# A change to a kernel

A Trainium2 kernel in raw Bass. Each change is traced through the code before it is run; then its result is given, and at the end why.

## The inputs

From the reference program:

~~~python
D_MODEL = 1024
BATCH = 1
SEQ = 512
DEPTH = 1
DA_HEADS = 8
DA_DH = 64
DA_QK = DA_HEADS * 2 * DA_DH
DA_V = DA_HEADS * 2 * DA_DH
DA_QBLOCK = 128
ROPE_THETA = 10000.0
GDN_HEADS = 8
GDN_DK = 128
GDN_DV = 128
GDN_QK = GDN_HEADS * GDN_DK
GDN_VW = GDN_HEADS * GDN_DV
GDN_CONV_DIM = 2 * GDN_QK + GDN_VW
CONV_K = 5
GDN_CHUNK = 64
N_EXPERTS = 16
EXPERT_FF = 2048
CAP_FACTOR = 2
NORM_EPS = 1e-6
IN_WIDTH = 2 * DA_QK + DA_V + GDN_CONV_DIM + GDN_VW + 4 * GDN_HEADS + 2 * D_MODEL
CHUNK = 64
BAND_PREV = 8
BAND = (BAND_PREV + 1) * CHUNK
REL_CLIP = 256
N_REL = REL_CLIP + CHUNK
W_A = D_MODEL // 2
HEAD_A = 64
H_A = W_A // HEAD_A
W_B = D_MODEL // 2
HEAD_B = 64
H_B = W_B // HEAD_B
DECAY_LORA = 64
A_LORA = 64
GATE_LORA = 128
D_FF = 4 * D_MODEL
ATT_COLS = 3 * W_A
RWKV_COLS = 3 * W_B + DECAY_LORA + A_LORA + GATE_LORA
GATE_COLS = 2 * D_MODEL
IN_COLS = ATT_COLS + RWKV_COLS + GATE_COLS
RMS_EPS = 1e-6
GN_EPS = HEAD_B * 1e-5
NEG_INF = -1e30
def setup_inputs(seed=0):
    out = dict(first_inputs(seed))
    for name, value in second_inputs(seed + 1).items():
        if name != "x":
            out[name + "_2"] = value
    return out
def setup_inputs(seed=0):
    import zlib
    import numpy as np
    out = dict(_drawn_inputs(seed))
    spreads = {}
    factors = {'gdn_norm_w': 3.597,
     'lambda_q1': 3.628,
     'lambda_k1': 8.0,
     'subln_w': 2.994,
     'norm2_w': 2.814,
     'lambda_k2': 2.856}
    for name, (base, spread) in spreads.items():
        noise = np.random.default_rng([zlib.crc32(name.encode()), seed]).standard_normal(out[name].shape)
        drawn = base * np.exp(spread * noise) if base else spread * noise
        out[name] = __import__('jax').numpy.asarray(drawn.astype(out[name].dtype))
    for name, factor in factors.items():
        out[name] = (out[name] * factor).astype(out[name].dtype)
    return out
~~~

## The kernel

This version passes the check below. Parts that the changes do not touch are left out, as marked.

~~~python
import math
from contextlib import ExitStack
import numpy as np
import concourse.bass as bass
from concourse import mybir
F32 = mybir.dt.float32
F32R = mybir.dt.float32r
ALU = mybir.AluOpType
ACT = mybir.ActivationFunctionType
AX = mybir.AxisListType
P = 128
T = 512
TC = T // P
D = 1024
DC = D // P
# ... lines 16 to 18 left out
HG = 4
# ... lines 20 to 94 left out
CHAINS = (
# ... lines 96 to 104 left out
    "n1_lo 8, n3_lo 8, n4_lo 8",
    "w_high 48, w2_high 65",
# ... lines 107 to 116 stand in the diff
    "at_scores 32, iv_step0 62, mo_used 192, iv_step3 31",
    "at_turned 32, iv_wide0 8, mo_turned 8",
# ... lines 119 to 134 left out
    "zn_sum 8, g_gate 2",
# ... lines 136 to 161 stand in the diff
    "sc_first0 4, t_tok 12",
    "sc_first1 4, t_ends_exp 3",
# ... lines 164 to 170 stand in the diff
    "prepared 4, b_negmax 16, iv_sel2 1",
# ... lines 172 to 219 left out
    "z_silu 8, mg_hi 8, pn1_u 4",
# ... lines 221 to 227 stand in the diff
    _words = _chain.replace(",", "").split()
# ... lines 229 to 236 left out
M_X = (M_SMALL + 1846) // 8 * 8
M_HT = M_X + TC * D
M_RING = M_HT + DC * T
SLOT = DC * 256
SLOTS = 3
M_HI = M_RING + 2 * SLOT
M_DYN = M_HI + 2 * SLOT
M_RSB = M_DYN + 29696
M_SIG = M_RSB + 512
M_LOW = M_SIG + 512
M_END = M_LOW + DC * T
def build_program(nc, a):
    ctx = ExitStack()
    with ctx:
        sbuf_at = (nc.sbuf_base + 127) // 128 * 128
        S = nc.alloc_sbuf_tensor_at("S", [P, M_LOW], F32, offset=sbuf_at)
        LOW = nc.alloc_sbuf_tensor_at("LOW", [P, M_END - M_LOW], F32, offset=sbuf_at + 4 * M_LOW)
        PS = ctx.enter_context(nc.psum_tensor("PS", [P, 8, 512], F32))
        sems = {}
        def sem(name):
            first = CHAIN_OF.get(name, (name, 0))[0]
            if first not in sems:
                sems[first] = ctx.enter_context(nc.semaphore(first))
            return sems[first]
        def count(name, value):
            return sem(name), value + CHAIN_OF.get(name, (name, 0))[1]
        def at(off, *shape):
            n = 1
            for s in shape:
                n *= s
            v = S[:, off:off + n] if off < M_LOW else LOW[:, off - M_LOW:off - M_LOW + n]
            if len(shape) == 2:
                v = v.rearrange("p (a b) -> p a b", a=shape[0])
            elif len(shape) == 3:
                v = v.rearrange("p (a b c) -> p a b c", a=shape[0], b=shape[1])
            return v
# ... lines 273 to 290 left out
        def spread(col, n):
            return col.unsqueeze(2).to_broadcast([P, col.shape[1], n])
        def every(m, k):
            return m.unsqueeze(1).to_broadcast([P, k, m.shape[1]])
        def grid(v, k):
            return v.rearrange("p (a b) -> p a b", a=k)
        ident, ones = const("ident"), const("ones")
        X = at(M_X, TC, D)
        RSB = at(M_RSB, T)
        HT = at(M_HT, DC, T)
        WH = [at(M_HI + s * SLOT, DC, 256) for s in range(2)]
        eps = small(1)
        ss = small(TC)
        lnv = small(TC)
        rs = small(TC)
        diag = small(TC, P)
        warm, eps2 = small(1), small(1)
# ... lines 308 to 327 left out
        rnorm = small(8, TC)
        rnorm_l = small(8, TC)
# ... lines 330 to 347 left out
        for gr in range(2):
# ... lines 349 to 369 left out
        def r32(v):
            first = M_LOW if v.tensor.name == LOW.name else 0
            g, o = divmod(first + v.offset - M_HT, SLOT)
            if g not in r_blocks:
                r_blocks[g] = nc.alloc_sbuf_tensor_at(f"r_block{g}", [P, SLOT], F32R, offset=sbuf_at + 4 * (M_HT + g * SLOT))
            return bass.AP(r_blocks[g][:, 0:1].tensor, o, [[SLOT, P]] + [list(d) for d in v.ap[1:]])
# ... lines 376 to 402 left out
        def parts_of(name):
            high = at(M_HI + turn_of[name] % 2 * SLOT, 4, T) if name[0] in ("v", "o") else WH[turn_of[name] % 2]
# ... lines 405 to 408 left out
            act.activation(warm, eps, ACT.Ln).then_inc(sem(tag + "_ln"), 1)
# ... lines 410 to 416 left out
                               accum_out=ss[:, tc:tc + 1]).then_inc(sem(tag + "_sq"), 1)
            act.wait_ge(*count(tag + "_sq", TC))
            act.activation(lnv, ss, ACT.Ln, bias=eps, scale=1.0 / D).then_inc(sem(tag + "_ln"), 1)
            act.wait_ge(*count(tag + "_ln", 2))
            act.activation(rs, lnv, ACT.Exp, scale=-0.5).then_inc(sem(tag + "_r"), 1)
# ... lines 422 to 426 left out
            act.activation(warm, eps, ACT.Ln).then_inc(sem("n1_ln"), 1)
# ... lines 428 to 435 left out
            act.activation(lnv, ss, ACT.Ln, bias=eps, scale=1.0 / D).then_inc(sem("n1_ln"), 1)
            act.wait_ge(*count("n1_ln", 2))
            act.activation(rs, lnv, ACT.Exp, scale=-0.5).then_inc(sem("n1_r"), 1)
# ... lines 439 to 445 left out
                        mm.then_inc(sem("n1_tp"), 1)
# ... lines 447 to 482 left out
        def keep_busy(pe, bank, n, width=256):
            for _ in range(n):
                pe.matmul(PS[:, bank, 0:width], ident, const("mask4")[:, 0:width], start=True, stop=True)
# ... lines 486 to 492 left out
        def split_tile(pe, out, w, off, low, arrive=None):
            high_w, low_w = w
            for dc in range(DC):
                if arrive:
                    pe.wait_ge(*count(arrive, dc + 1))
                wh, wl = (r32(v[:, dc, off:off + P]) for v in (high_w, low_w))
                pe.matmul(out, wh, r32(HT[:, dc, :]), start=(dc == 0), stop=False)
                pe.matmul(out, wh, r32(low[:, dc, :]), start=False, stop=False)
                mm = pe.matmul(out, wl, r32(HT[:, dc, :]), start=False, stop=(dc == DC - 1))
            return mm
        def split_tile_from(pe, out, w, off, high, low):
            high_w, low_w = w
            for dc in range(DC):
                wh, wl = (r32(v[:, dc, off:off + P]) for v in (high_w, low_w))
# ... lines 507 to 535 left out
        oss = at(A0 + 6320, TC, 8)
        oln = at(A0 + 6352, TC, 8)
        ors = at(A0 + 6384, TC, 8)
# ... lines 539 to 545 left out
        A_SCALE = 64 ** -0.5
# ... lines 547 to 623 left out
                        .then_inc(sem("ab_turned"), 1)
# ... lines 625 to 649 left out
            act.activation(tmp16b, tmp16, ACT.Exp, scale=-1.0).then_inc(sem("ab_exp"), 1)
# ... lines 651 to 653 left out
        def attention_act(act):
# ... lines 655 to 666 left out
                mm.then_inc(sem("qk_rot"), 1)
# ... lines 668 to 674 left out
                    act.activation(ABR[0:64, :], PS[0:64, 3, :], ACT.Copy).then_inc(sem("ab_raw"), 1)
# ... lines 676 to 683 left out
            act.activation(NEG_EG, GC, ACT.Exp).then_inc(sem("ab_decays"), 1)
            act.activation(GL, GLAST, ACT.Exp).then_inc(sem("ab_decays"), 1)
            act.wait_ge(*count("ab_kd", 2))
            act.activation(KD, KD, ACT.Exp).then_inc(sem("ab_decays"), 1)
            def exps(i):
# ... lines 689 to 691 left out
                for t in range(2):
                    act.activation(pr[:, i % 2, t, :], PS[:, 2 * (i % 2) + t, :], ACT.Exp,
                                   bias=nmx[:, i % 4, t:t + 1], scale=A_SCALE,
                                   accum_out=sums[:, i, t:t + 1]).then_inc(sem("at_exp"), 1)
            def copy_turned(i):
# ... lines 697 to 699 left out
                act.activation(pT[:, i % 2, :], PS[:, 4 + i % 2, :], ACT.Copy).then_inc(sem("at_pt"), 1)
            def squares(h):
# ... lines 702 to 704 left out
                for tc in range(TC):
                    mm = act.activation(osq[:, tc, :], OA[:, tc, h * P:(h + 1) * P], ACT.Square, accum_out=oss[:, tc, h:h + 1])
                mm.then_inc(sem("an_sq"), 1)
            for s in range(A_STEPS + 2):
                if s < A_STEPS:
                    exps(s)
                if s == 1:
                    act.wait_ge(*count("ab_turned", 1))
                    act.activation(GCT[0:64, :], PS[0:64, 4, 192:320], ACT.Copy).then_inc(sem("ab_rows"), 1)
                if s >= 2:
# ... lines 715 to 726 stand in the diff
                act.wait_ge(*count("an_turned", h + 1))
                act.activation(OT[:, h, :], PS[:, 4 + h % 2, :], ACT.Copy, scale=sub_scaled).then_inc(sem("an_ot"), 1)
        def prepare_dve(dve):
            dve.memset(eps, EPS).then_inc(sem("eps_set"), 1)
            dve.memset(eps2, EPS * EPS).then_inc(sem("eps_set"), 1)
        def lambda_dve(dve):
# ... lines 733 to 741 left out
            dve.tensor_reduce(lam_e, lam_p, AX.X, ALU.add).then_inc(sem("lam_sum"), 1)
        def attention_dve(dve):
            def sine(p):
                dve.wait_ge(*count("qk_rot", p + 1))
# ... lines 746 to 791 left out
            def maxima(i):
                b = 2 * (i % 2)
                dve.wait_ge(*count("at_scores", i + 1))
                dve.tensor_reduce(mx[:, i % 4, :], PS[:, b:b + 2, :], AX.X, ALU.max).then_inc(sem("at_max"), 1)
# ... lines 796 to 798 left out
            def mix(i):
                dve.wait_ge(*count("at_exp", 2 * (i + 1)))
                dve.reciprocal(rcp[:, i, :], sums[:, i, :]).then_inc(sem("at_rcp"), 1)
# ... lines 802 to 814 left out
            for s in range(A_STEPS + 2):
# ... lines 816 to 818 left out
                    maxima(s)
# ... lines 820 to 825 stand in the diff
                dve.tensor_tensor(o, o, spread(ors[:, :, h], P), ALU.mult).then_inc(sem("an_scaled"), 1)
        RAW = at(M_DYN, 12, T)
        TOK = at(M_DYN + 6144, 12, T)
# ... lines 829 to 832 left out
        BACK = (7, 6, 5, 4, 0, 1, 2, 3)
# ... lines 834 to 845 left out
        def block_of(c):
            return slice(c * P, (c + 1) * P)
# ... lines 848 to 1101 left out
        def turn_back_pe(pe, gr, places):
            for i in places:
                pe.wait_ge(*count("gn_scaled", 8 * gr + i + 1))
# ... lines 1105 to 1109 left out
                for c in range(TC):
                    mm = pe.transpose(PS[:, 4 + i % 2, block_of(c)], TOK[:, BACK[i], block_of(c)], ident)
# ... lines 1112 to 1117 left out
        def group_act(act, gr):
            def tanh(gi):
                act.wait_ge(*count("gc_tap", 4 * (gi + 1)))
                if gi >= 2:
                    act.wait_ge(*count("gc_silu", gi - 1))
                act.activation(TH[:, gi % 2, :], ACC[:, gi % 2, :], ACT.Tanh).then_inc(sem("gc_tanh"), 1)
            def turn_back(i):
                act.wait_ge(*count("gn_turned", 8 * gr + i + 1))
                act.activation(RAW[:, BACK[i], :], PS[:, 4 + i % 2, :], ACT.Copy).then_inc(sem("gn_back"), 1)
            for j in range(12):
                gi = 12 * gr + j
                if j % 2 == 0 and gi not in (0, 12):
# ... lines 1130 to 1135 stand in the diff
                    act.wait_ge(*count("gc_silu", gi - 1))
# ... lines 1137 to 1139 left out
                        act.wait_ge(*count(f"sc_state{d}", 3))
# ... lines 1141 to 1150 stand in the diff
                for d, hl in {6: ((0, 0),), 7: ((0, 1), (0, 2)), 8: ((0, 3),), 9: ((1, 0), (1, 1)), 10: ((1, 2), (1, 3))}.get(j, ()):
                    act.wait_ge(*count("gd_neg", 2 * gr + d + 1))
                    for c in range(TC):
# ... lines 1154 to 1162 stand in the diff
            for i in range(HG, 2 * HG):
                turn_back(i)
        def group_dve(dve, gr):
            def sum_squares(j):
                n = 8 * gr + j
                dve.wait_ge(*count("gn_sq", n + 1))
                dve.tensor_reduce(rnorm[:, j, :], grid(SQ[:, j % 2, :], TC), AX.X, ALU.add).then_inc(sem("gn_ss"), 1)
            def silu(j):
                n = 12 * gr + j
# ... lines 1172 to 1177 stand in the diff
                if j == 11:
# ... lines 1179 to 1188 left out
                if 1 <= j < 11:
# ... lines 1190 to 1195 stand in the diff
                    if n:
                        dve.wait_ge(*count("gc_tap", 4 * gi + n))
                    dve.scalar_tensor_tensor(ACC[:, gi % 2, :], PB[:, gi % 2, tap:tap + T], w, ACC[:, gi % 2, :],
# ... lines 1199 to 1210 stand in the diff
        def group_pool(pool, gr):
            if gr:
                split_pool(pool, ("g", gr, 1))
            for j in range(8):
# ... lines 1215 to 1218 left out
                if n >= 2:
                    pool.wait_ge(*count("gn_ss", n - 1))
                pool.tensor_tensor(SQ[:, j % 2, :], TOK[:, j, :], TOK[:, j, :], ALU.mult).then_inc(sem("gn_sq"), 1)
# ... lines 1222 to 1327 left out
                pool.tensor_tensor(t, t, spread(rnorm[:, j, :], P), ALU.mult).then_inc(sem("gn_scaled"), 1)
# ... lines 1329 to 1435 left out
                        dve.tensor_copy(q["S"], PS[:, 4 * d + 3, :]).then_inc(sem(f"sc_state{d}"), 1)
                        continue
                    dve.tensor_tensor(grid(q["S"], HG), grid(q["S"], HG), beta_col(GL, d, c, gr), ALU.mult)\
                        .then_inc(sem(f"sc_faded{d}"), 1)
                    dve.wait_ge(*count(f"sc_faded{d}", 2 * gr + s))
                    dve.tensor_tensor(q["S"], q["S"], PS[:, 4 * d + 3, :], ALU.add).then_inc(sem(f"sc_state{d}"), 1)
# ... lines 1442 to 1502 left out
                act.activation(ZT[:, h % 2, :], ZS[:, h % 2, :], ACT.Tanh, scale=0.5).then_inc(sem("z_tanh"), 1)
# ... lines 1504 to 1540 left out
                .then_inc(sem("og_low"), 1)
# ... lines 1542 to 1638 left out
            act.activation(warm, eps, ACT.Ln).then_inc(sem("n2_ln"), 1)
# ... lines 1640 to 1645 left out
            act.activation(lnv, ss, ACT.Ln, bias=eps, scale=1.0 / D).then_inc(sem("n2_ln"), 1)
            act.wait_ge(*count("n2_ln", 2))
            act.activation(rs, lnv, ACT.Exp, scale=-0.5).then_inc(sem("n2_r"), 1)
# ... lines 1649 to 1684 left out
                    dve.scalar_tensor_tensor(xs, PS[:, 4 * half + tc, :], 0.5, xs, ALU.mult, ALU.add).then_inc(sem("x1_done"), 1)
# ... lines 1686 to 1847 left out
            mm.then_inc(sem("ro_turned"), 1)
# ... lines 1849 to 1852 left out
            mm.then_inc(sem("ro_turned"), 1)
# ... lines 1854 to 2029 left out
                        act.activation(ETH, PS[:, 2 + g, :], ACT.Tanh, scale=0.5).then_inc(sem("mo_tanh"), 1)
# ... lines 2031 to 2038 left out
                            .then_inc(sem("mo_he"), 1)
# ... lines 2040 to 2045 left out
                                       PS[c * CAP:(c + 1) * CAP, 6 + half, :], ACT.Copy).then_inc(sem("mo_y"), 1)
# ... lines 2047 to 2153 left out
            act.activation(lnv3, lnv3, ACT.Ln, bias=eps2, scale=1.0 / D).then_inc(sem("n3_ln"), 1)
            act.wait_ge(*count("n3_ln", 1))
            act.activation(rs, lnv3, ACT.Exp, scale=-0.5).then_inc(sem("n3_r"), 1)
# ... lines 2157 to 2211 left out
        for hf in range(2):
# ... lines 2213 to 2224 left out
        turn2 = {n: k for k, n in enumerate(splits2)}
# ... lines 2226 to 2228 left out
        turn_full2 = {n: k for k, n in enumerate(full2)}
# ... lines 2230 to 2234 left out
        def after2(name):
            k = turn2[name] + 1
            return splits2[k] if k < len(splits2) else None
        def split2_act(act, name):
# ... lines 2239 to 2241 left out
                act.wait_ge(*count(done, value))
# ... lines 2243 to 2248 stand in the diff
                for tc in range(2 * name[1], 2 * name[1] + 2):
                    weighted_rows_pool(pool, tc)
            pool.wait_ge(*count("w2_high", turn2[name] + 1))
# ... lines 2252 to 2256 left out
        def await_split2(pe, name):
            pe.wait_ge(*count("w2_low", turn2[name] + 1))
        def parts2(name):
            high = at(M_HI + turn_full2[name] % 2 * SLOT, 4, T) if name[0] in ("v", "o") else high2(name)
            return high, slot2(name)
# ... lines 2262 to 2264 left out
        x2_dram = nc.dram_tensor("x_between", (P, TC * D), F32, kind="Internal").ap()
# ... lines 2266 to 2381 left out
                act.activation(V2[:, tc, :], PS[:, 4 + tc, :], ACT.Copy, scale=rs[:, tc:tc + 1]).then_inc(sem("b_v_done"), 1)
# ... lines 2383 to 2405 left out
                    act.activation(EG2_OUT[j], PS[:, 7, :], ACT.Copy).then_inc(sem("eg2_done"), 1)
# ... lines 2407 to 2530 left out
                        .then_inc(sem("r_gates"), 1)
# ... lines 2532 to 2635 left out
                dve.tensor_tensor(f, PS[:, i % 4, :], RSB, ALU.mult).then_inc(sem("r_copied"), 1)
# ... lines 2637 to 2670 left out
        gm, gv, gl_ = small(32), small(32), small(32)
        s_gneps = small(1)
# ... lines 2673 to 2943 left out
        def rout_pe(pe):
# ... lines 2945 to 2949 left out
            for m in range(4):
# ... lines 2951 to 2954 left out
                for tc in range(TC):
# ... lines 2956 to 2973 stand in the diff
            rstd = grid(gv, TC)
            for half in range(2):
                c, n = slice(256 * half, 256 * half + 256), TC + 2 * half
# ... lines 2977 to 2986 left out
            for m in range(4):
                dve.wait_ge(*count("g_ybt", m + 1))
# ... lines 2989 to 2994 stand in the diff
            s = slice(tc * P, (tc + 1) * P)
# ... lines 2996 to 3001 left out
        def half_tile(pe, k, m, j):
            out, parts, (high, low) = PS[:, 2 * m + j, :], parts2(("m", k, m)), ((YAH, YAT), (YBT, YBL))[m]
            for dc in range(4):
                wh, wl = (r32(v[:, dc, P * j:P * j + P]) for v in parts)
                pe.matmul(out, wh, r32(high[:, dc, :]), start=(dc == 0), stop=False)
                pe.matmul(out, wh, r32(low[:, dc, :]), start=False, stop=False)
                mm = pe.matmul(out, wl, r32(high[:, dc, :]), start=False, stop=(dc == 3))
            return mm
        def first_merge_pe(pe):
            pe.wait_ge(*count("y_lo", 4))
            await_split2(pe, ("m", 0, 0))
            for j in range(2):
                half_tile(pe, 0, 0, j).then_inc(sem("m2_proj"), 1)
        def merge2_pe(pe):
            for k, m in MERGE2[1:]:
                if (k, m) == (0, 1):
                    pe.wait_ge(*count("g_ybl", 4))
                await_split2(pe, ("m", k, m))
# ... lines 3020 to 3031 left out
            for j in range(4):
                half, kh = divmod(j, 2)
                await_split2(pe, ("o", j))
                if j == 1:
                    pe.wait_ge(*count("m2_lo", DC))
                for tc in range(TC):
                    if j == 0:
                        pe.wait_ge(*count("m2_done", 13 + tc))
                    out2_tile(pe, PS[:, 4 * half + tc, :], parts2(("o", j)), kh, tc).then_inc(sem("o2_proj"), 1)
        def merge2_act(act):
# ... lines 3042 to 3044 left out
            for k in range(4):
                for m in (2, 3):
                    for name in ahead.get((k, m), ()):
                        split2_act(act, name)
                    for j in range(2):
                        g, gate = 8 * (m - 2) + 2 * k + j, MG_T[:, 2 * (m - 2) + j, :]
                        act.wait_ge(*count("m2_scaled", 4 * k + 2 * (m - 2) + j + 1))
                        act.activation(gate, gate, ACT.Tanh, scale=0.5, bias=s_gbh[:, g:g + 1]).then_inc(sem("m2_tanh"), 1)
            for j in range(1, 4):
# ... lines 3054 to 3060 stand in the diff
                        .then_inc(sem("o2_copied"), 1)
# ... lines 3062 to 3068 stand in the diff
                for m in range(2):
# ... lines 3070 to 3087 left out
                for j in range(2):
# ... lines 3089 to 3092 left out
                    dve.tensor_copy(r32(MT[:, n, :]), MG_N2[:, j, :]).then_inc(sem("m2_hi"), 1)
                    dve.wait_ge(*count("m2_hi", n + 1))
# ... lines 3095 to 3103 stand in the diff
        def post_square_act(act, tag, U, tc):
# ... lines 3105 to 3121 stand in the diff
        U1L = at(B2 + 8192, FH, T)
        RL = at(B2 + 25600, 2, T)
        UD = [at(B2 + (26624 + D * tc if tc < 3 else 21504), D) for tc in range(TC)]
        ROWF = at(B2 + 20480, D)
# ... lines 3126 to 3132 stand in the diff
                for dc in range(DC):
# ... lines 3134 to 3155 stand in the diff
                    wh, wl = parts2(("d", f // 2))
                    first, last = f % FH == 0, f % FH == FH - 1
                    for n in range(8):
                        tc, half = n // 2, n % 2
                        s = slice(512 * half, 512 * half + 512)
                        uh, ul = r32(U1H[:, f % FH, block_of(tc)]), r32(U1L[:, f % FH, block_of(tc)])
                        pe.matmul(PS[:, n, :], uh, r32(grid(wh.rearrange("p a b -> p (a b)"), 2)[:, f % 2, s]),
                                  start=first, stop=False)
                        pe.matmul(PS[:, n, :], uh, r32(wl[:, f % 2, s]), start=False, stop=False)
                        mm = pe.matmul(PS[:, n, :], ul, r32(grid(wh.rearrange("p a b -> p (a b)"), 2)[:, f % 2, s]),
# ... lines 3166 to 3194 stand in the diff
                        split2_act(act, after2(("u", t // 2)))
                for j in range(8 * hf, 8 * hf + 8):
                    if after2(("d", j)):
                        split2_act(act, after2(("d", j)))
                if hf == 0:
                    act.wait_ge(*count("dn_proj", 8))
# ... lines 3201 to 3221 stand in the diff
                if t == FH:
                    dve.wait_ge(*count("dn_proj", 8))
                r, hi = RL[:, t % 2, :], U1H[:, t % FH, :]
                dve.wait_ge(*count("up_proj", t + 1))
                if t >= 2:
                    dve.wait_ge(*count("up_lo", t - 1))
# ... lines 3228 to 3233 left out
                dve.tensor_tensor(r32(U1L[:, t % FH, :]), r, rounded(hi), ALU.subtract).then_inc(sem("up_lo"), 1)
            dve.wait_ge(*count("rowf_in", 16))
            dve.wait_ge(*count("dn_part", 8))
# ... lines 3237 to 3258 stand in the diff
            inverse2_pe(pe)
# ... lines 3260 to 3288 left out
        def block2_sp(sp):
            sp.wait_ge(*count("mo_used", 24 * PAIRS))
            for n, (src, shape, done, value) in enumerate(loads2):
# ... lines 3292 to 3295 left out
                if n == where2[("e", 0)]:
                    sp.wait_ge(*count("n3_lo", DC))
                    sp.wait_ge(*count("x2_done", TC))
                    sp.dma_start(x2_dram, S[:, M_X:M_X + TC * D]).then_inc(sem("x2_kept"), 16)
# ... lines 3300 to 3302 left out
                for j in range(3):
                    if n == where2[("r", j + 1)]:
                        o = B2 + (19968, 22016, 18432)[j]
                        sp.wait_ge(*count("eg2_done", 2 * j + 2))
# ... lines 3307 to 3309 left out
                if n == where2[("m", 0, 0)]:
# ... lines 3311 to 3314 left out
                    sp.dma_start(LNR.rearrange("p a b -> p (a b)"), a["rows"][3].unsqueeze(0).to_broadcast([P, D]))\
# ... lines 3316 to 3322 left out
                if n == where2[("o", 3)]:
                    sp.wait_ge(*count("m2_proj", 26))
                    sp.dma_start(S[:, M_X:M_X + TC * D], x2_dram).then_inc(sem("x2_back"), 16)
                    sp.dma_start(ROWM, a["rows"][1].unsqueeze(0).to_broadcast([P, D])).then_inc(sem("x2_back"), 16)
                if n == where2[("d", 0)]:
                    sp.wait_ge(*count("pn1_x", TC))
                    sp.dma_start(ROWF, a["rows"][2].unsqueeze(0).to_broadcast([P, D])).then_inc(sem("rowf_in"), 16)
                if n >= SLOTS:
# ... lines 3331 to 3340 stand in the diff
            first = list(where)
# ... lines 3342 to 3344 left out
            for tc in range(TC):
                sp.dma_start(X[:, tc, :], x_v[:, tc, :]).then_inc(sem(f"x_in{tc}"), 16)
# ... lines 3347 to 3355 left out
            for n, (src, done, value) in enumerate(loads):
# ... lines 3357 to 3475 left out
~~~

## The check

Each version is built for the chip and then run in the instruction-level simulator with its race detector on. The run must end, and the outputs must be finite and agree with the reference within bounds. A version can fail by a data race, a semaphore race, a deadlock, NaN or inf, wrong values, a read of memory that it has not written, or a refusal by the build. The simulator fills memory that was never written with NaN and refuses most reads of bytes that still belong to an earlier tile.

## Change 1, to the kernel above

~~~diff
--- before.py
+++ after.py
@@ -107,10 +107,10 @@
     "w_low 48, w2_low 65",
     "gct_out 32, ot_out 32, x2_kept 16, eg2_out 48, eg2_back 32",
     "ot_back 16, mo_once0 16, x2_back 32",
-    "x_back 16, mo_once1 16, stored 64",
+    "x_back 16, mo_once1 16, stored 80",
     "n1_tp 8, n2_tp 8, n3_tp 8, n4_tp 8",
     "qk_proj 16, iv_c32_0 16, ro_logits 1, iv_c32_3 8, up_proj 32",
-    "qk_rot 16, ab_turned 1, ro_turned 2, dn_proj 23",
+    "qk_rot 16, ab_turned 1, ro_turned 2, dn_proj 22",
     "v_proj 16, iv_c16_0 2, mo_gathered 18, eg2_proj 6",
     "ab_proj 2, b_qk 8, iv_c32_2 8, up_hi 32",
     "ab_cum 1, iv_rows0 16, mo_hturned 32, b_v 8, iv_c16_2 1, up_lo 32",
@@ -136,26 +136,27 @@
     "mg_proj 32, m2_proj 26",
     "out_proj 16, o2_proj 16",
     "n1_sq 4, wab_high 1, n2_sq 4, n3_sq 4, n4_sq 4",
-    "n1_ln 2, n2_ln 2, n3_ln 1, n4_ln 2",
-    "n1_r 1, ab_raw 1, n2_r 1, n3_r 1, n4_r 1",
+    "n1_ln 2, n2_ln 2, n3_ln 1, n4_ln 1",
+    "n1_r 1, ab_raw 1, n2_r 1, n3_r 1",
     "n1_ht 8, n2_first 4, n3_ht 8, n4_ht 8",
     "qk_raw 16, ab_rows 1, ro_exp 1, m2_tanh 16",
     "v_done 8, iv_asm0 20, mo_x 64, o2_copied 8",
     "lam_exp 1, iv_diag0 12, b_qk_done 8, iv_low2 5, pn2_ln 4",
-    "ab_exp 2, iv_lt0 2, mo_he 32, b_v_done 4, iv_asm2 10, pn2_r 2",
+    "ab_exp 2, iv_lt0 2, mo_he 32, b_v_done 4, iv_asm2 10",
     "ab_ln 2, iv_zero0 4, b_exp 32, iv_diag2 6",
     "ab_decays 3, iv_pt0 8, b_pt 16, iv_lt2 1",
-    "at_exp 64, iv_c32_1 16, mo_tanh 32, eg2_done 6, pn1_ln 2",
-    "at_pt 32, iv_c16_1 2, mo_y 32, pn1_r 1",
+    "at_exp 64, iv_c32_1 16, mo_tanh 32, eg2_done 6, pn1_ln 5",
+    "at_pt 32, iv_c16_1 2, mo_y 32",
     "an_sq 8, iv_rows1 16, mo_selt 16, pn1_sq 4",
     "an_ln 2, iv_step1 62, b_yat 4",
-    "an_r 1, iv_wide1 8, r_copied 14",
+    "iv_wide1 8, r_copied 14",
+    "an_r 1, gn_r 2, g_r 1, pn1_r 4, n4_r 1, pn2_r 4",
     "an_ot 8, f1_sq 4, up_relu 32",
     "gp_copied 24, f1_ln 2, dn_copied 8",
     "gc_tanh 24, f1_r 1, pn2_sq 4",
     "gt_copied 24, r_lora 2",
-    "gn_ln 2, r_gates 8",
-    "gn_r 2, t_sq 4",
+    "gn_ln 6, r_gates 8",
+    "t_sq 4",
     "gn_back 16, t_ln 4",
     "gd_eg 4, t_rn 4",
     "gd_decay 16, t_exps 12",
@@ -164,7 +165,7 @@
     "zn_sq 8, og_high 4, s_rhs_copied 4",
     "zn_ln 10, s_sa_copied 4, g_ybl 4",
     "zn_r 8, y_lo 4, g_sq 4",
-    "z_tanh 8, og_low 4, g_ln 3",
+    "z_tanh 8, og_low 4, g_ln 2",
     "mg_tanh 16, y_hi 1, g_ybt 4",
     "ext_set 3, b_masked 1",
     "eps_set 2, b_biased 16, iv_zero2 2",
@@ -221,7 +222,7 @@
     "z_og 8, mg_lo 8, pn1_x 4",
     "mg_done 16, up_sq 32",
     "mg_sum 8, ro_weights 1, ro_scaled 1, pn2_u 4",
-    "x1_done 8, pn2_x 4",
+    "x1_done 8, pn2_x 5",
 )
 CHAIN_OF = {}
 for _chain in CHAINS:
@@ -715,12 +716,10 @@
                     copy_turned(s - 2)
                 if s >= 9 and (s - 9) % TC == 0:
                     squares((s - 9) // TC)
-            act.activation(warm, eps, ACT.Ln).then_inc(sem("an_ln"), 1)
+            act.activation(warm, eps, ACT.Sqrt).then_inc(sem("an_ln"), 1)
             squares(AH - 1)
             act.wait_ge(*count("an_sq", AH))
-            act.activation(oln, oss, ACT.Ln, bias=eps, scale=1.0 / P).then_inc(sem("an_ln"), 1)
-            act.wait_ge(*count("an_ln", 2))
-            act.activation(ors, oln, ACT.Exp, scale=-0.5).then_inc(sem("an_r"), 1)
+            act.activation(oln, oss, ACT.Sqrt, bias=eps, scale=1.0 / P).then_inc(sem("an_ln"), 1)
             split_act(act, ("g", 0, 1))
             act.wait_ge(*count("prepared", 4))
             for h in range(AH):
@@ -820,6 +819,8 @@
                 if s >= 8 and (s - 8) % TC == 0:
                     output((s - 8) // TC)
             output(AH - 1)
+            dve.wait_ge(*count("an_ln", 2))
+            dve.reciprocal(ors, oln).then_inc(sem("an_r"), 1)
             dve.wait_ge(*count("an_r", 1))
             for h in range(AH):
                 o = OA[:, :, h * P:(h + 1) * P]
@@ -1130,6 +1131,10 @@
                     split_act(act, after(("g", gr, j // 2)))
                 if j >= 1:
                     tanh(gi - 1)
+                if j == 11:
+                    act.activation(warm, eps, ACT.Sqrt).then_inc(sem("gn_ln"), 1)
+                    act.wait_ge(*count("gn_ss", 8 * (gr + 1)))
+                    act.activation(rnorm_l, rnorm, ACT.Sqrt, bias=eps).then_inc(sem("gn_ln"), 1)
                 act.wait_ge(*count("gp_pad", gi + 1))
                 tile = 8 * (j // 4) + HG * gr + j % 4
                 if gi >= 2:
@@ -1141,10 +1146,8 @@
                 act.activation(ACC[:, gi % 2, :], PB[:, gi % 2, 2:2 + T], ACT.Copy, scale=half_conv[:, 5 * tile + 2:5 * tile + 3])\
                     .then_inc(sem("gp_copied"), 1)
                 if j == 11:
-                    act.wait_ge(*count("gn_ss", 8 * (gr + 1)))
-                    act.activation(rnorm_l, rnorm, ACT.Ln, bias=eps).then_inc(sem("gn_ln"), 1)
-                    act.wait_ge(*count("gn_ln", gr + 1))
-                    act.activation(rnorm, rnorm_l, ACT.Exp, scale=-0.5).then_inc(sem("gn_r"), 1)
+                    act.wait_ge(*count("gn_ln", 3 * gr + 1))
+                    act.activation(warm, eps, ACT.Tanh).then_inc(sem("gn_ln"), 1)
                 if j >= 2:
                     act.wait_ge(*count("gt_turned", gi - 1))
                     act.activation(TOK[:, j - 2, :], PS[:, 2 + (gi - 2) % 2, :], ACT.Copy).then_inc(sem("gt_copied"), 1)
@@ -1154,9 +1157,9 @@
                         e = DE[d][:, hl, block_of(c)]
                         mm = act.activation(e, e, ACT.Exp, bias=NGC[:, d, c, HG * gr + hl:HG * gr + hl + 1])
                     mm.then_inc(sem("gd_decay"), 1)
-            tanh(12 * gr + 11)
             for i in range(HG):
                 turn_back(i)
+            tanh(12 * gr + 11)
             for i in range(2):
                 act.wait_ge(*count("gt_turned", 12 * gr + 11 + i))
                 act.activation(TOK[:, 10 + i, :], PS[:, 6 + i, :], ACT.Copy).then_inc(sem("gt_copied"), 1)
@@ -1172,6 +1175,14 @@
                 dve.wait_ge(*count("gc_tanh", n + 1))
                 dve.scalar_tensor_tensor(RAW[:, j, :], TH[:, n % 2, :], 1.0, ACC[:, n % 2, :], ALU.add, ALU.mult)\
                     .then_inc(sem("gc_silu"), 1)
+            def scale_keys():
+                dve.wait_ge(*count("gn_ln", 3 * gr + 2))
+                dve.reciprocal(rnorm, rnorm_l).then_inc(sem("gn_r"), 1)
+                dve.wait_ge(*count("gn_r", gr + 1))
+                for i in range(HG):
+                    t = grid(TOK[:, BACK[i], :], TC)
+                    dve.tensor_tensor(t, t, spread(rnorm[:, BACK[i], :], P), ALU.mult).then_inc(sem("gn_scaled"), 1)
+                dve.tensor_scalar(rnorm[:, 0:4, :], rnorm[:, 0:4, :], P ** -0.5, None, ALU.mult).then_inc(sem("gn_q"), 1)
             for j in range(12):
                 gi = 12 * gr + j
                 tile = 8 * (j // 4) + HG * gr + j % 4
@@ -1190,6 +1201,9 @@
                     silu(j - 1)
                 if 4 <= j < 11:
                     sum_squares(j - 4)
+                if j == 11:
+                    scale_keys()
+                    silu(10)
                 dve.wait_ge(*count("gp_copied", gi + 1))
                 for n, tap in enumerate((0, 1, 3, 4)):
                     w = half_conv[:, 5 * tile + tap:5 * tile + tap + 1]
@@ -1199,12 +1213,6 @@
                                              ALU.mult, ALU.add).then_inc(sem("gc_tap"), 1)
                 if gi == 0:
                     dve.wait_ge(*count("ot_out", 32))
-            dve.wait_ge(*count("gn_r", gr + 1))
-            for i in range(HG):
-                t = grid(TOK[:, BACK[i], :], TC)
-                dve.tensor_tensor(t, t, spread(rnorm[:, BACK[i], :], P), ALU.mult).then_inc(sem("gn_scaled"), 1)
-            dve.tensor_scalar(rnorm[:, 0:4, :], rnorm[:, 0:4, :], P ** -0.5, None, ALU.mult).then_inc(sem("gn_q"), 1)
-            silu(10)
             silu(11)
         def beta_of(d, h):
             return BETA[:, :, 8 * d + h:8 * d + h + 1].to_broadcast([P, TC, P])
@@ -2243,6 +2251,8 @@
             act.activation(r32(high2(name)), slot2(name), ACT.Copy).then_inc(sem("w2_high"), 1)
         def split2_pool(pool, name):
             w = slot2(name)
+            if name == ("u", 0):
+                pool.wait_ge(*count("pn1_x", TC))
             if name == ("o", 1):
                 pool.wait_ge(*count("m2_lo", DC))
             if name in (("qk", 0), ("qk", 1)):
@@ -2956,18 +2966,18 @@
                     mm = pe.transpose(PS[:, 2 + m % 2, block_of(tc)], YTOK[:, tc, block_of(m)], ident)
                 mm.then_inc(sem("g_turned"), 1)
         def rout_act(act):
-            act.activation(warm, eps, ACT.Ln).then_inc(sem("g_ln"), 1)
+            act.activation(warm, eps, ACT.Sqrt).then_inc(sem("g_ln"), 1)
             act.wait_ge(*count("g_var", TC))
-            act.activation(gl_, gv, ACT.Ln, bias=s_gneps, scale=1.0 / 64).then_inc(sem("g_ln"), 1)
-            act.wait_ge(*count("g_ln", 2))
-            act.activation(gv, gl_, ACT.Exp, scale=-0.5).then_inc(sem("g_ln"), 1)
+            act.activation(gl_, gv, ACT.Sqrt, bias=s_gneps, scale=1.0 / 64).then_inc(sem("g_ln"), 1)
             for name in (("m", 0, 1), ("m", 1, 0)):
                 split2_act(act, name)
             for m in range(4):
                 act.wait_ge(*count("g_turned", m + 1))
                 act.activation(r32(YBT[:, m, :]), PS[:, 2 + m % 2, :], ACT.Copy).then_inc(sem("g_ybt"), 1)
         def rout_dve(dve):
-            dve.wait_ge(*count("g_ln", 3))
+            dve.wait_ge(*count("g_ln", 2))
+            dve.reciprocal(gv, gl_).then_inc(sem("g_r"), 1)
+            dve.wait_ge(*count("g_r", 1))
             dve.wait_ge(*count("g_bonus", 4))
             dve.wait_ge(*count("g_gate", 2))
             dve.wait_ge(*count("g_cent", TC))
@@ -2989,6 +2999,7 @@
                 dve.tensor_tensor(r32(YBL[:, m, :]), PS[:, 2 + m % 2, :], rounded(YBT[:, m, :]), ALU.subtract)\
                     .then_inc(sem("g_ybl"), 1)
         UT = at(B2 + 15360, TC, D)
+        UW = at(M_LOW, TC, D)
         ROWM = at(B2 + 25600, D)
         MTL2 = [at(B2 + (12288 + T * k if k < 4 else T * (k - 4)), T) for k in range(DC)]
         def out2_tile(pe, out, w, kh, tc):
@@ -3054,7 +3065,7 @@
                 split2_act(act, ("o", j))
             for half in range(2):
                 if half:
-                    act.activation(warm, eps, ACT.Ln).then_inc(sem("pn1_ln"), 1)
+                    act.activation(warm, eps, ACT.Sqrt).then_inc(sem("pn1_ln"), 1)
                 for tc in range(TC):
                     act.wait_ge(*count("o2_proj", 8 * half + 4 + tc + 1))
                     act.activation(UT[:, tc, 512 * half:512 * half + 512], PS[:, 4 * half + tc, :], ACT.Copy, scale=0.5)\
@@ -3062,7 +3073,7 @@
                     if half:
                         act.wait_ge(*count("o2_copied", 4 + tc + 1))
                         post_square_act(act, "pn1", UT, tc)
-            post_norm_act(act, "pn1")
+                        post_root_act(act, "pn1", tc)
         MG_N2 = at(B2 + 10240, 2, T)
         def merge2_dve(dve):
             for k in range(4):
@@ -3095,9 +3106,12 @@
                     dve.tensor_tensor(r32(MTL2[n]), MG_N2[:, j, :], rounded(MT[:, n, :]), ALU.subtract).then_inc(sem("m2_lo"), 1)
             dve.wait_ge(*count("x2_back", 32))
             for tc in range(TC):
-                dve.wait_ge(*count("pn1_sq", tc + 1))
-                dve.tensor_tensor(UT[:, tc, :], UT[:, tc, :], ROWM, ALU.mult).then_inc(sem("pn1_u"), 1)
-            post_norm_dve(dve, "pn1", UT)
+                dve.wait_ge(*count("o2_copied", 4 + tc + 1))
+                dve.tensor_tensor(UW[:, tc, :], UT[:, tc, :], ROWM, ALU.mult).then_inc(sem("pn1_u"), 1)
+                post_rate_dve(dve, "pn1", tc, tc + 2)
+                dve.wait_ge(*count("pn1_u", tc + 1))
+                dve.scalar_tensor_tensor(X[:, tc, :], UW[:, tc, :], rs[:, tc:tc + 1], X[:, tc, :], ALU.mult, ALU.add)\
+                    .then_inc(sem("pn1_x"), 1)
         SQJ = at(B2 + 24576, D)
         def rows_of(U, tc):
             return U[tc] if isinstance(U, list) else U[:, tc, :]
@@ -3105,17 +3119,13 @@
             if tc:
                 act.wait_ge(*count(tag + "_sq", tc))
             act.activation(SQJ, rows_of(U, tc), ACT.Square, accum_out=ss[:, tc:tc + 1]).then_inc(sem(tag + "_sq"), 1)
-        def post_norm_act(act, tag):
-            act.wait_ge(*count(tag + "_sq", TC))
-            act.activation(lnv, ss, ACT.Ln, bias=eps, scale=1.0 / D).then_inc(sem(tag + "_ln"), 1)
-            act.wait_ge(*count(tag + "_ln", 2))
-            act.activation(rs, lnv, ACT.Exp, scale=-0.5).then_inc(sem(tag + "_r"), 1)
-        def post_norm_dve(dve, tag, U):
-            dve.wait_ge(*count(tag + "_r", 1))
-            for tc in range(TC):
-                dve.wait_ge(*count(tag + "_u", tc + 1))
-                dve.scalar_tensor_tensor(X[:, tc, :], rows_of(U, tc), rs[:, tc:tc + 1], X[:, tc, :], ALU.mult, ALU.add)\
-                    .then_inc(sem(tag + "_x"), 1)
+        def post_root_act(act, tag, tc):
+            act.wait_ge(*count(tag + "_sq", tc + 1))
+            act.activation(lnv[:, tc:tc + 1], ss[:, tc:tc + 1], ACT.Sqrt, bias=eps, scale=1.0 / D).then_inc(sem(tag + "_ln"), 1)
+        def post_rate_dve(dve, tag, tc, roots):
+            dve.wait_ge(*count(tag + "_ln", roots))
+            dve.reciprocal(rs[:, tc:tc + 1], lnv[:, tc:tc + 1]).then_inc(sem(tag + "_r"), 1)
+            dve.wait_ge(*count(tag + "_r", tc + 1))
         FT = D_FF // P
         FH = FT // 2
         U1H = at(B2, FH, T)
@@ -3126,7 +3136,7 @@
         UF = [at(B2 + 16384 + D * tc, D) for tc in range(TC)]
         def ffn_pe(pe):
             pe.wait_ge(*count("o2_copied", 4))
-            keep_busy(pe, 0, 12)
+            keep_busy(pe, 0, 3)
             pe.wait_ge(*count("o2_copied", 8))
             for tc in range(TC):
                 pe.wait_ge(*count("pn1_x", tc + 1))
@@ -3134,22 +3144,40 @@
                     mm = pe.transpose(PS[:, dc, block_of(tc)], X[:, tc, block_of(dc)], ident)
                     if tc == TC - 1:
                         mm.then_inc(sem("n4_tp"), 1)
+            def first_up_tiles():
+                wh, wl = parts2(("u", 0))
+                pe.wait_ge(*count("w2_high", turn2[("u", 0)] + 1))
+                for n in range(DC + 1):
+                    if n < DC:
+                        pe.wait_ge(*count("n4_lo", n + 1))
+                    for t, dc in ((0, n), (1, n - 1)):
+                        if 0 <= dc < DC:
+                            w = r32(wh[:, dc, P * t:P * t + P])
+                            pe.matmul(PS[:, t, :], w, r32(HT[:, dc, :]), start=(dc == 0), stop=False)
+                            pe.matmul(PS[:, t, :], w, r32(LOW4[:, dc, :]), start=False, stop=False)
+                await_split2(pe, ("u", 0))
+                for t in range(2):
+                    for dc in range(DC):
+                        mm = pe.matmul(PS[:, t, :], r32(wl[:, dc, P * t:P * t + P]), r32(HT[:, dc, :]), start=False, stop=(dc == DC - 1))
+                    mm.then_inc(sem("up_proj"), 1)
             for hf in range(2):
                 for t in range(FH * hf, FH * hf + FH):
-                    if t % 2 == 0:
+                    if t % 2 == 0 and t:
                         await_split2(pe, ("u", t // 2))
                     if hf and t < FH + 4:
                         pe.wait_ge(*count("dn_part", t - FH + 1))
                     if t >= 4:
                         pe.wait_ge(*count("up_relu", t - 3))
-                    split_tile(pe, PS[:, t % 4, :], parts2(("u", t // 2)), P * (t % 2), LOW4, None if t else "n4_lo")\
-                        .then_inc(sem("up_proj"), 1)
+                    if t == 0:
+                        first_up_tiles()
+                    if t >= 2:
+                        split_tile(pe, PS[:, t % 4, :], parts2(("u", t // 2)), P * (t % 2), LOW4).then_inc(sem("up_proj"), 1)
                     if t == 2:
                         spread_rates_pe(pe, "n4", "n4_lo")
                 pe.wait_ge(*count("up_relu", FH * hf + FH))
                 if hf:
                     pe.wait_ge(*count("dn_part", 8))
-                for f in range(FH * hf, FH * hf + FH - 2 * hf):
+                for f in range(FH * hf, FH * hf + FH - 4 * hf):
                     if f % 2 == 0:
                         await_split2(pe, ("d", f // 2))
                     pe.wait_ge(*count("up_lo", f + 1))
@@ -3166,29 +3194,36 @@
                                        start=False, stop=last)
                     if f % 2 == 1:
                         mm.then_inc(sem("dn_proj"), 1)
-            await_split2(pe, ("d", FT // 2 - 1))
-            pe.wait_ge(*count("up_lo", FT))
-            wh, wl = parts2(("d", FT // 2 - 1))
-            for n in range(8):
+            def last_down(piece, n):
+                j = FT // 2 - 2 + piece
+                await_split2(pe, ("d", j))
+                wh, wl = parts2(("d", j))
                 tc, s = n // 2, slice(512 * (n % 2), 512 * (n % 2) + 512)
                 for f in range(2):
-                    uh, ul = r32(U1H[:, FH - 2 + f, block_of(tc)]), r32(U1L[:, FH - 2 + f, block_of(tc)])
+                    at_f = FH - 4 + 2 * piece + f
+                    uh, ul = r32(U1H[:, at_f, block_of(tc)]), r32(U1L[:, at_f, block_of(tc)])
                     high = r32(grid(wh.rearrange("p a b -> p (a b)"), 2)[:, f, s])
                     pe.matmul(PS[:, n, :], uh, high, start=False, stop=False)
                     pe.matmul(PS[:, n, :], uh, r32(wl[:, f, s]), start=False, stop=False)
-                    mm = pe.matmul(PS[:, n, :], ul, high, start=False, stop=(f == 1))
-                mm.then_inc(sem("dn_proj"), 1)
+                    mm = pe.matmul(PS[:, n, :], ul, high, start=False, stop=(piece == 1 and f == 1))
+                if piece:
+                    mm.then_inc(sem("dn_proj"), 1)
+            pe.wait_ge(*count("up_lo", FT))
+            for n in range(5):
+                last_down(0, n)
+            for n in range(5):
+                last_down(1, n)
+            for n in range(5, 8):
+                last_down(0, n)
+                last_down(1, n)
         def ffn_act(act):
             split2_act(act, ("u", 0))
             norm_out_act(act, "n4", "pre_ffn")
             split2_act(act, ("u", 1))
-            act.activation(warm, eps, ACT.Ln).then_inc(sem("n4_ln"), 1)
             for tc in range(TC):
                 post_square_act(act, "n4", X, tc)
             act.wait_ge(*count("n4_sq", TC))
-            act.activation(lnv, ss, ACT.Ln, bias=eps, scale=1.0 / D).then_inc(sem("n4_ln"), 1)
-            act.wait_ge(*count("n4_ln", 2))
-            act.activation(rs, lnv, ACT.Exp, scale=-0.5).then_inc(sem("n4_r"), 1)
+            act.activation(lnv, ss, ACT.Sqrt, bias=eps, scale=1.0 / D).then_inc(sem("n4_ln"), 1)
             for hf in range(2):
                 for t in range(FH * hf, FH * hf + FH):
                     if t % 2 == 0 and t:
@@ -3201,21 +3236,14 @@
                     for n in range(8):
                         act.activation(UD[n // 2][:, 512 * (n % 2):512 * (n % 2) + 512], PS[:, n, :], ACT.Copy)\
                             .then_inc(sem("dn_part"), 1)
-            act.activation(warm, eps, ACT.Ln).then_inc(sem("pn2_ln"), 1)
             for tc in range(TC):
                 act.wait_ge(*count("dn_copied", 2 * tc + 2))
                 post_square_act(act, "pn2", UD, tc)
-                if tc < 2:
-                    continue
-                c = slice(0, 3) if tc == 2 else slice(3, 4)
-                act.wait_ge(*count("pn2_sq", tc + 1))
-                act.activation(lnv[:, c], ss[:, c], ACT.Ln, bias=eps, scale=1.0 / D).then_inc(sem("pn2_ln"), 1)
-                act.wait_ge(*count("pn2_ln", 2 * tc - 2))
-                act.activation(rs[:, c], lnv[:, c], ACT.Exp, scale=-0.5).then_inc(sem("pn2_r"), 1)
-                if tc == 2:
-                    act.activation(warm, eps, ACT.Ln).then_inc(sem("pn2_ln"), 1)
+                post_root_act(act, "pn2", tc)
         def ffn_dve(dve):
             norm_low_dve(dve, "n4", LOW4, "pre_ffn")
+            dve.wait_ge(*count("n4_ln", 1))
+            dve.reciprocal(rs, lnv).then_inc(sem("n4_r"), 1)
             norm_dve(dve, "n4")
             spread_rates_dve(dve, "n4")
             for t in range(FT):
@@ -3237,22 +3265,23 @@
             def weighted(tc):
                 dve.wait_ge(*count("dn_copied", 2 * tc + 2))
                 dve.tensor_tensor(UF[tc], UD[tc], ROWF, ALU.mult).then_inc(sem("pn2_u"), 1)
-            def finished(tc):
-                dve.wait_ge(*count("pn2_u", tc + 1))
-                dve.scalar_tensor_tensor(X[:, tc, :], UF[tc], rs[:, tc:tc + 1], X[:, tc, :], ALU.mult, ALU.add)\
+            def finished(tc, c=slice(0, D)):
+                dve.scalar_tensor_tensor(X[:, tc, c], UF[tc][:, c], rs[:, tc:tc + 1], X[:, tc, c], ALU.mult, ALU.add)\
                     .then_inc(sem("pn2_x"), 1)
             for n in range(8):
-                dve.wait_ge(*count("dn_proj", 15 + n + 1))
+                dve.wait_ge(*count("dn_proj", 14 + n + 1))
                 u = UD[n // 2][:, 512 * (n % 2):512 * (n % 2) + 512]
                 dve.tensor_tensor(u, u, PS[:, n, :], ALU.add).then_inc(sem("dn_copied"), 1)
-                if n in (1, 3, 5):
+                if n % 2:
                     weighted(n // 2)
-            dve.wait_ge(*count("pn2_r", 1))
-            for tc in range(3):
-                finished(tc)
-            weighted(3)
-            dve.wait_ge(*count("pn2_r", 2))
-            finished(3)
+                if 4 <= n < 7:
+                    post_rate_dve(dve, "pn2", n - 4, n - 3)
+                    dve.wait_ge(*count("pn2_u", n - 3))
+                    finished(n - 4)
+            post_rate_dve(dve, "pn2", 3, 4)
+            dve.wait_ge(*count("pn2_u", 4))
+            finished(3, slice(0, 512))
+            finished(3, slice(512, D))
         def block2_pe(pe):
             band_pe(pe)
             shift_pe(pe)
@@ -3331,10 +3360,10 @@
                     sp.wait_ge(*count(loads2[n - SLOTS][2], loads2[n - SLOTS][3]))
                 sp.dma_start(slot2(list(where2)[n]), src).then_inc(sem(f"w2_loaded{n % SLOTS}"), 16)
             out_v = a["out"][0].rearrange("(tc p) d -> p tc d", p=P)
-            for tc in range(TC):
-                sp.wait_ge(*count("pn2_x", tc + 1))
-                sp.dma_start(out_v[:, tc, :], X[:, tc, :]).then_inc(sem("stored"), 16)
-            sp.wait_ge(*count("stored", 16 * TC))
+            for n, (tc, c) in enumerate(((0, slice(0, D)), (1, slice(0, D)), (2, slice(0, D)), (3, slice(0, 512)), (3, slice(512, D)))):
+                sp.wait_ge(*count("pn2_x", n + 1))
+                sp.dma_start(out_v[:, tc, c], X[:, tc, c]).then_inc(sem("stored"), 16)
+            sp.wait_ge(*count("stored", 80))
         block = ctx.enter_context(nc.Block())
         @block.sync
         def _(sp):
~~~

### Trace

1. The hunks in order.
- CHAINS: new counts stored 80, dn_proj 22, n4_ln 1, pn1_ln 5, gn_ln 6, g_ln 2, pn2_x 5. A new chain is "an_r 1, gn_r 2, g_r 1, pn1_r 4, n4_r 1, pn2_r 4".
- Attention: Ln/Exp becomes ScalarE Sqrt plus a DVE reciprocal into ors.
- group_act and group_dve: the root moves to the start of j == 11. A warm Tanh is added, scale_keys moves up, and turn_back(0..3) goes before tanh(11).
- split2_pool: ("u", 0) waits for pn1_x.
- rout: Sqrt, then a DVE reciprocal into gv.
- merge2: UW in LOW, per-row rates for pn1.
- ffn: keep_busy 3, first_up_tiles, last_down, n4 and pn2 rates on DVE.
- SP: five stores.

2. Counts.
- dn_proj: hf 0 gives 8 (f 0..15). hf 1 runs `range(FH * hf, FH * hf + FH - 4 * hf)`, f 16..27, giving 6. last_down with piece 1 gives 8. The total is 22, and DVE waits 14+n+1.
- pn1_ln: 1 warm + 4 roots = 5; the waits are tc+2.
- pn2_ln: 4 roots; waits 1..4.
- gn_ln: 3 per group. The waits are 3gr+1 (ACT) and 3gr+2 (DVE), so 1, 2 and 4, 5.
- pn2_x: 3 + 2 = 5. stored: 5·16 = 80.
- Every count agrees.

3. The new `_r` chain: could an increment from another engine meet a wait? The visible increments are all DVE reciprocals, in the order an, gn, gn, g, pn1 ×4, n4, pn2 ×4, which is the chain's order. No two engines share it.

4. Attention. DVE waits an_ln 2 after output(AH-1). ACT reaches that Sqrt after squares(AH-1), which needs only DVE's outputs. `dve.wait_ge(*count("an_r", 1))` stays before ors is used as an operand. No circle.

5. Group, ACT j == 11: tanh(10), warm Sqrt, wait gn_ss 8(gr+1), Sqrt of rnorm. Does DVE produce gn_ss 8 before it blocks in scale_keys? The loop calls sum_squares(j-4) for j 4..10, hence 0..6. Number 7 must lie in the left-out lines under `if j == 11:`, since every other line of that loop is visible and the old gn_r wait needed it too. Those lines precede scale_keys. The Pool square of TOK[7] needs the copy that ACT made at j = 9. ACT has issued that already.

6. scale_keys waits gn_ln 3gr+2, takes the reciprocal, waits gn_r, then scales TOK[7,6,5,4]. Pool's reads of those rows are over, because gn_ss 8 followed gn_sq 8. The in-place scaling of rnorm[0:4] comes after the gn_r wait. silu(10) then waits gc_tanh 12gr+11, which tanh(10) supplied before the root. ACT's copy into ACC[1] at j = 11 waits gc_silu gi-1: for gr 0, 10, so silu(9) has run. ACC[0] is still read by silu(10), another slot.

7. ACT now does turn_back(0..3) before tanh(11). turn_back(i) waits gn_turned, which needs PE, which needs gn_scaled i+1 from scale_keys; scale_keys precedes silu(11) on DVE. A deadlock would need PE to place the transposes of raw tile 11 before turn-backs 0..3. The deciding PE lines are left out. The old DVE scaled the keys before silu(10) and silu(11), and the old ACT took the turn-backs before gt_turned 11 and 12, which fits PE doing the turn-backs first. This remains a residual risk.

8. warm is written twice per group. The wait on gn_ln 3gr+1 orders the second write. From gr 0's Tanh to gr 1's Sqrt: ACT's later tanh(11) raises gc_tanh, silu(11) waits for it, and ACT in gr 1 waits for gc_silu beyond 12. ScalarE is strict FIFO by the Trainium skill's tensor engine page, and squares() likewise increments only on its last activation. Other warm writes are followed by DVE waits (an_ln 2, g_ln 2) that ACT depends on later.

9. rout: gv is read by Sqrt, then overwritten by the reciprocal after g_ln 2; readers follow g_r 1. Closed.

10. UW = at(M_LOW, TC, D): 4·1024 = 4096 words, and LOW holds DC·T = 4096. It fits. Who else reads those bytes? The first write waits o2_copied 5, hence o2_proj of the last output pieces, so every earlier PE read of LOW in the merges has finished. The LOW users in left-out lines on other engines cannot be checked. The later LOW4 writes come from DVE after pn1_x, through PE's transposes and ACT's n4_ht. UT is no longer overwritten, so dropping the pn1_sq wait loses nothing; U1L's reach into UT (15360) comes after DVE has waited for all roots.

11. post_root_act waits its own sq count, writes lnv[:, tc]; DVE waits, writes rs[:, tc], waits pn1_r. `pn1_u` tc+1 is waited before UW is read. Good.

12. Pool's pn1_x wait at ("u", 0): pn1 needs the "o" splits, already earlier in Pool's order, and x2_back loaded at ("o", 3). PE needs the u low half only after n4_lo. No circle.

13. first_up_tiles. n=0: wait n4_lo 1, bank 0 dc 0. n=1: wait n4_lo 2, bank 0 dc 1, bank 1 dc 0. n=8: bank 1 dc 7. Is bank 1 still holding transposed X at n=1? n4_lo 2 means chunk 1, bank 1, was consumed. Each bank has one start, at its dc 0, and the low products close with stop at dc 7. Two up_proj increments follow; t=1 issues nothing; t=2 resumes with split_tile.

14. n4: ACT's Sqrt raises n4_ln 1; DVE waits it after norm_low_dve, writes rs, and norm_dve follows. The former rs readers in pn1 are on DVE and earlier, ordered through pn1_x.

15. last_down: pieces are d 14 and 15, at_f = 12..15, matching f 28..31 mod 16. Both high halves must live together: parity of turn_full2 gives two buffers; d 15's split follows d 13, with dn_proj 14 supplied by the loop. No group restarts: start stays False after f = 16. Increments come in order n 0..7, so DVE reads bank n only after its last product; PE then writes other banks.

16. pn2 tail. n=4: rate 0 needs dn_copied 2. n=6: rate 2 needs dn_copied 6, raised at n=5. After n=7: rate 3 needs 8. UF, UD, ROWF and SQJ occupy 16384–20480, 26624–29696 and 21504–22528, 20480–21504, 24576–25600: disjoint. The last row's halves raise pn2_x 4 and 5, matching the SP's slices.

17. The removed post_norm helpers: the visible caller pn1 is replaced; f1's counts 4, 2, 1 fit the tagged norm near line 408. Sqrt followed by a reciprocal equals the old exponent of -0.5 times the logarithm.

18. Weighing: no printed line yields a fault. The riskiest new accesses are UW over LOW, closed by `dve.wait_ge(*count("o2_copied", 4 + tc + 1))`, and bank 1's early matmul, closed by the n4_lo n+1 wait. The unseen PE order in step 7 is the chief doubt. The version is expected to pass.

Verdict before the run: it passes the check (chance of passing: 80 in 100).

### Result

The version passed the check. It also gave the right result on a Trainium2 chip.

## Why change 1 passed

A near version failed with a data race:

~~~text
PsumBankConflict: PSUM bank conflict (core 0): PE WRITE(PS) and the earlier Activation READ(PS) both use PSUM bank 1, partitions 0-31, and nothing orders them: the earlier instruction is Activation instruction #1062 and engine PE is only synchronized with Activation instructions through #1061.
Prior Instruction I-12709 : ACT Activation wait:S[n1_tp]>=26 out=[dt.float32r@r_block0_587_set+512:[[2048, 128], [1, 512]]] in=[dt.float32@PS_set+512:[[4096, 128], [1, 512]], 0, dt.float32@S_49_set+3471:[[52760, 128], [1, 1]], 0] func=ActivationFunctionType.Copy  update:S[n1_ht]++1
[cut]
~~~

From that version to this one:

~~~diff
--- before.py
+++ after.py
@@ -3148,10 +3148,12 @@
                 wh, wl = parts2(("u", 0))
                 pe.wait_ge(*count("w2_high", turn2[("u", 0)] + 1))
-                for dc in range(DC):
-                    pe.wait_ge(*count("n4_lo", dc + 1))
-                    for t in range(2):
-                        w = r32(wh[:, dc, P * t:P * t + P])
-                        pe.matmul(PS[:, t, :], w, r32(HT[:, dc, :]), start=(dc == 0), stop=False)
-                        pe.matmul(PS[:, t, :], w, r32(LOW4[:, dc, :]), start=False, stop=False)
+                for n in range(DC + 1):
+                    if n < DC:
+                        pe.wait_ge(*count("n4_lo", n + 1))
+                    for t, dc in ((0, n), (1, n - 1)):
+                        if 0 <= dc < DC:
+                            w = r32(wh[:, dc, P * t:P * t + P])
+                            pe.matmul(PS[:, t, :], w, r32(HT[:, dc, :]), start=(dc == 0), stop=False)
+                            pe.matmul(PS[:, t, :], w, r32(LOW4[:, dc, :]), start=False, stop=False)
                 await_split2(pe, ("u", 0))
                 for t in range(2):
~~~

The place that could most easily have broken is `first_up_tiles`, which starts products in banks 0 and 1 while transposed chunks of `X` are still being taken out of those banks. PE's transposes put chunk `dc` in bank `dc`, so bank 1 is free only once chunk 1 has been copied out.

The near version waited `n4_lo` 1 and then issued both `t = 0` and `t = 1` for chunk 0. Its message names a PE write and the earlier Activation read of bank 1. That read waits `S[n1_tp]>=26`. `n4_tp` follows three counts of 8, so this is 24 + 2, chunk 1; its output at `r_block0` + 512 is `HT[:, 1, :]`. PE was synchronized only through #1061. The PE instruction is not named, but is likely the `t = 1`, `dc = 0` product.

Now `for t, dc in ((0, n), (1, n - 1))` gives bank 1 its first write at `n = 1`, after `pe.wait_ge(*count("n4_lo", n + 1))` has required 2. The rule, that two engines' uses of one PSUM bank in the same 32-partition quadrant must be ordered, is in the message (bank 1, partitions 0-31); the Trainium skill's PSUM page gives the hardware error behind it. That `n4_lo` 2 follows the chunk 1 copy rests on left-out lines and on the passing run.

The trace in hindsight. The forecast was right. Step 13 decided it: the question about bank 1 is the near version's fault, closed by the skewed wait. The recounts hold: `dn_proj` 8 + 6 + 8 = 22, `pn1_ln` 1 + 4 = 5, `pn2_x` 3 + 2 = 5, LOW 4096 words.

Steps 5 (`sum_squares(7)`), 7 (PE's turn-back order), 10 (other users of LOW), 15 (the split's wait) and 17 (the f1 norm) rested on left-out lines. Step 13 also took from unseen lines that `n4_lo` 2 follows the copy. The result settles step 7's deadlock doubt and shows that the checker met no race over UW.

To carry over. When matmuls are started early in PSUM banks that another engine is still emptying, check for each bank's first write that the wait before it covers that bank's own read-out, not only the operand chunk being multiplied.
